# A change to a kernel

A Trainium2 kernel in Tile for eight cores. Each change is traced through the code before it is run; then its result is given, and at the end why.

## The inputs

From the reference program:

~~~python
D_MODEL = 1024
BATCH = 1
SEQ = 512
DEPTH = 2
CTX_LEN = 256
GRID_W = 64
HEAD_DIM = 64
ROPE_THETA = 10000.0
NORM_EPS = 1e-6
MOD_CHUNKS = 6
GLA_HEADS = 4
GLA_DK = 32
GLA_DV = 64
GLA_GATE_RANK = 16
GLA_GATE_TAU = 16.0
GLA_CHUNK = 64
GLA_WIDTH = GLA_HEADS * GLA_DV
SWA_Q_HEADS = 6
SWA_KV_HEADS = 2
SWA_WINDOW = 128
SWA_BLOCK = 128
SWA_WIDTH = SWA_Q_HEADS * HEAD_DIM
GQA_Q_HEADS = 6
GQA_KV_HEADS = 2
GQA_BLOCK = 128
GQA_WIDTH = GQA_Q_HEADS * HEAD_DIM
MIX_WIDTH = GLA_WIDTH + SWA_WIDTH + GQA_WIDTH
IN_SIZES = (
    GLA_HEADS * GLA_DK,
    GLA_HEADS * GLA_DK,
    GLA_WIDTH,
    GLA_WIDTH,
    2 * GLA_GATE_RANK,
    SWA_WIDTH,
    SWA_KV_HEADS * HEAD_DIM,
    SWA_KV_HEADS * HEAD_DIM,
    GQA_WIDTH,
    GQA_KV_HEADS * HEAD_DIM,
    GQA_KV_HEADS * HEAD_DIM,
)
IN_TOTAL = sum(IN_SIZES)
FFN_DIM = 2816
FFN_CONV = 3
kernel_name = "hybrid_gla_swa_gqa_prefix_dit"
_drawn_inputs = setup_float32
def setup_float32(seed: int = 0) -> dict:
    key = jax.random.key(0)
    ks = jax.random.split(key, 24)
    f32 = jnp.float32
    D, L, F = D_MODEL, DEPTH, FFN_DIM
    def nrm(k, shape, scale):
        return jax.random.normal(k, shape, f32) * scale
    return {
        'x': nrm(ks[0], (BATCH, SEQ, D), 1.0),
        'c': nrm(ks[1], (BATCH, D), 1.0),
        'ctx': nrm(ks[2], (BATCH, CTX_LEN, D), 1.0),
        'c_ctx': nrm(ks[3], (D,), 1.0),
        'w_mod': nrm(ks[4], (L, D, MOD_CHUNKS * D), 0.5 * D ** -0.5),
        'b_mod': nrm(ks[5], (L, MOD_CHUNKS * D), 0.01),
        'attn_pre_norm': 1.0 + nrm(ks[6], (L, D), 0.05),
        'attn_post_norm': 1.0 + nrm(ks[7], (L, D), 0.05),
        'ffn_pre_norm': 1.0 + nrm(ks[8], (L, D), 0.05),
        'ffn_post_norm': 1.0 + nrm(ks[9], (L, D), 0.05),
        'w_in': nrm(ks[10], (L, D, IN_TOTAL), D ** -0.5),
        'gla_w_gate': nrm(ks[11], (L, 2, GLA_GATE_RANK, GLA_HEADS * GLA_DK), GLA_GATE_RANK ** -0.5),
        'gla_b_gate': nrm(ks[12], (L, 2, GLA_HEADS * GLA_DK), 0.1),
        'gla_out_norm': 1.0 + nrm(ks[13], (L, GLA_DV), 0.05),
        'swa_sink': nrm(ks[14], (L, SWA_Q_HEADS), 0.5),
        'gqa_q_norm': 1.0 + nrm(ks[15], (L, HEAD_DIM), 0.05),
        'gqa_k_norm': 1.0 + nrm(ks[16], (L, HEAD_DIM), 0.05),
        'w_out': nrm(ks[17], (L, MIX_WIDTH, D), MIX_WIDTH ** -0.5),
        'ffn_w_up': nrm(ks[18], (L, D, 2 * F), D ** -0.5),
        'ffn_conv_w': nrm(ks[19], (L, FFN_CONV, 2 * F), FFN_CONV ** -0.5),
        'ffn_conv_b': nrm(ks[20], (L, 2 * F), 0.01),
        'ffn_w_down': nrm(ks[21], (L, F, D), F ** -0.5),
    }
def setup_float32(seed=0):
    import zlib
    import numpy as np
    out = dict(_drawn_inputs(seed))
    spreads = {}
    factors = {'ffn_post_norm': 2.726,
     'gla_b_gate': 3.56,
     'gla_out_norm': 3.241,
     'swa_sink': 8.0,
     'gqa_q_norm': 8.0,
     'gqa_k_norm': 8.0,
     'ffn_conv_b': 8.0}
    for name, (base, spread) in spreads.items():
        noise = np.random.default_rng([zlib.crc32(name.encode()), seed]).standard_normal(out[name].shape)
        drawn = base * np.exp(spread * noise) if base else spread * noise
        out[name] = jnp.asarray(drawn.astype(out[name].dtype))
    for name, factor in factors.items():
        out[name] = (out[name] * factor).astype(out[name].dtype)
    return out
def setup_inputs():
    return {k: jnp.asarray(v).astype(jnp.bfloat16) for k, v in setup_float32(0).items()}
~~~

## The kernel

This version passes the check below. Parts that the changes do not touch are left out, as marked.

~~~python
import ml_dtypes
import numpy as np
import concourse.bass as bass
from concourse import mybir
BF = mybir.dt.bfloat16
F32 = mybir.dt.float32
ACT = mybir.ActivationFunctionType
ALU = mybir.AluOpType
AXX = mybir.AxisListType.X
CORES = ("core_a", "core_b", "hbm")
GROUP = [list(range(8))]
EPS = 1e-6
# ... lines 13 to 22 left out
def _tables():
    bf = ml_dtypes.bfloat16
    inv = 10000.0 ** (-np.arange(16, dtype=np.float64) / 16)
    rope = np.zeros((8, 96, 2, 64), np.float32)
    rope[:, :, 0, :] = 1.0
    for r in range(8):
        col = np.arange(64)
        ar = np.full((64, 1), float(r)) * inv[None]
        ac = col[:, None] * inv[None]
# ... lines 32 to 47 left out
    mk = np.zeros((96, 2, 96), np.float32)
    s, t = pos[:, None], pos[None, :]
    for d in range(2):
        inc = same & ((s <= t) if d == 0 else (s >= t))
        mid = blk * 32 + (15 if d == 0 else 16)
# ... lines 53 to 58 left out
    cpk = np.zeros((8, 128, 512 + 390 + 192 + 192), np.float32)
    cpk[:, :, 0:512] = mask
    cpk[:, 0:96, 512:902] = tri.reshape(96, 390)
    cpk[:, 0:96, 902:1094] = lk.reshape(96, 192)
    cpk[:, 0:96, 1094:1286] = mk.reshape(96, 192)
    return dict(
        rope=rope.reshape(8, 96, 128),
        cpk=cpk.astype(bf),
        ident=np.eye(128, dtype=np.float32).astype(bf),
    )
def kernel(tc, ins, outs):
    nc = tc.nc
    E = mybir.EngineType
    with (
# ... lines 73 to 85 stand in the diff
        self.cc = self.cm.__enter__()
        self.outs = outs
        self.i = 0
    def send(self, src, pat, kind="repeat"):
        d, sem = self.outs[self.i], self.cc.sems[self.i]
        n = self.cc.remote_dma_broadcast_einops(d, src, remote_sem=sem, **{kind: pat})
        self.cc.wait_inc(sem, n, acquire=[d])
# ... lines 93 to 114 stand in the diff
        return wk.tile(shape, dt, name="f15", tag="f15", bufs=3)
# ... lines 116 to 122 stand in the diff
        SP.dma_start(out=wmod[:, 0, 1024 * c:1024 * c + 1024], in_=ins["w_mod"][0, :, 1024 * c:1024 * c + 1024])
    xb = wk.tile([96, 1024], BF, name="xb", tag="xn", bufs=2)
    S.dma_start(out=xb[0:64, :], in_=ins["x"][0])
    S.dma_start(out=xb[64:96, :], in_=ins["ctx"][0])
    ident = cst.tile([128, 128], BF, name="ident")
    SP.dma_start(out=ident[:], in_=nc.inline_tensor(tb["ident"], name="ident_t")[:, :])
    rows = cst.tile([128, 128], BF, name="rows")
# ... lines 130 to 177 stand in the diff
    qDbd = cst.tile([128, 2, 4, 96], BF, name="qDbd")
# ... lines 179 to 184 stand in the diff
    S.activation(cf[:, 2:4], cf[:, 0:2], ACT.Exp, scale=-1.0)
    S.activation(cf[:, 4:6], cf[:, 2:4], ACT.Ln, bias=1.0)
    V.scalar_tensor_tensor(out=cf[:, 0:2], in0=c_sb[:], scalar=0.0, in1=cf[:, 4:6], op0=ALU.min, op1=ALU.subtract)
    S.activation(cf[:, 6:8], cf[:, 0:2], ACT.Exp)
    V.tensor_tensor(out=sc[:], in0=cf[:, 6:8], in1=c_sb[:], op=ALU.mult)
    def mod_cols(groups, dst):
        pt = one()
        n = 0
        for l, c in groups:
            for k in range(8):
                T.matmul(pt[:, 2 * n:2 * n + 2], lhsT=wmod[:, l, c * 1024 + k * 128:c * 1024 + k * 128 + 128], rhs=sc[:], start=True, stop=True)
                n += 1
# ... lines 197 to 202 stand in the diff
    V.tensor_copy(rT[:], rp[:, 0:128])
    def mod_finish(l, red, which, out):
        c0 = 48 * l + 24 * which
        for j in range(2):
            b = rT[:, c0 + 8 * j:c0 + 8 * j + 8].unsqueeze(2).to_broadcast([128, 8, 2])
# ... lines 208 to 220 stand in the diff
        for n in range(2):
            junk = wk.tile([96, 512], BF, name="junk", tag="junk")
            S.activation(junk[0:nt], x[0:nt, 512 * n:512 * n + 512], ACT.Square, accum_out=ss[0:nt, n:n + 1])
            if n == 0:
                V.tensor_scalar(ss[0:nt, 2:3], ss[0:nt, 0:1], 1.0 / 1024, EPS, op0=ALU.mult, op1=ALU.add)
        rs = wk.tile([96, 1], F32, name="rs", tag="rs", bufs=2)
        S.activation(rs[0:nt], ss[0:nt, 1:2], ACT.Ln, scale=1.0 / 1024, bias=ss[0:nt, 2:3])
        S.activation(rs[0:nt], rs[0:nt], ACT.Exp, scale=-0.5)
        return rs
    def norm_T(nm, nt):
        rs = norm_stat(nm, nt)
# ... lines 232 to 247 stand in the diff
    sb_ = one()
    skv = smr[:, 384:396].rearrange("o (l h q) -> o l h q", l=2, h=2)
    for h in range(2):
# ... lines 251 to 255 left out
    sinks = cst.tile([128, 8], F32, name="sinks")
    V.tensor_copy(sinks[:, 0:7], sb_[:, 0:7])
    V.tensor_copy(sinks[0:64, 7:8], sb_[0:64, 7:8])
    gon = cst.tile([96, 2, 64], BF, name="gon")
    V.tensor_copy(gon[:].rearrange("p l d -> p (l d)"), bc[0:96, 256:384])
    kc = cst.tile([96, 3, 64], F32, name="kc")
    ks = cst.tile([96, 3, 2, 64], F32, name="ks")
    qc = cst.tile([96, 2, 64], F32, name="qc")
    qs = cst.tile([96, 2, 64], F32, name="qs")
    lr = lambda ap: ap.unsqueeze(1).to_broadcast([96, 2, 64])
    V.tensor_copy(kc[:, 0], rope[:, 0])
    V.tensor_tensor(out=kc[:, 1:3], in0=lr(rope[:, 0]), in1=bc[0:96, 128:256].rearrange("p (l d) -> p l d", l=2), op=ALU.mult)
    V.tensor_tensor(out=qc[:], in0=lr(rope[:, 0]), in1=bc[0:96, 0:128].rearrange("p (l d) -> p l d", l=2), op=ALU.mult)
    V.tensor_copy(ks[:, 0], lr(rope[:, 1]))
    for b in range(2):
        sn = rope[:, 1].rearrange("p (a b c) -> p a b c", a=2, b=2)[:, :, b]
        for l in range(2):
            wkn = bc[0:96, 128 + 64 * l:192 + 64 * l].rearrange("p (a b c) -> p a b c", a=2, b=2)[:, :, 1 - b]
            wqn = bc[0:96, 64 * l:64 + 64 * l].rearrange("p (a b c) -> p a b c", a=2, b=2)[:, :, 1 - b]
            for h in range(2):
# ... lines 276 to 284 stand in the diff
        cwv = ins["ffn_conv_w"][:, :, :].rearrange("l t (a n) -> (l t a) n", a=2)
        cbv = ins["ffn_conv_b"][:, :].rearrange("l (a n) -> (l a) n", a=2)
        P.memset(rows2[:], 0.0)
        SP.dma_start(out=rows2[0:16, :], in_=ins["attn_post_norm"].rearrange("l (r q) -> (l r) q", q=128))
        SP.dma_start(out=rows2[16:32, :], in_=ins["ffn_post_norm"].rearrange("l (r q) -> (l r) q", q=128))
        for f in range(3):
            m = 128 if f < 2 else 96
            SP.dma_start(out=rows2[32 + 16 * f:44 + 16 * f, 0:m], in_=cwv[:, bass.ds(pid * 352 + 128 * f, m)])
            SP.dma_start(out=rows2[44 + 16 * f:48 + 16 * f, 0:m], in_=cbv[:, bass.ds(pid * 352 + 128 * f, m)])
    def cwc(l, f, part, tap):
        return 32 + 16 * f + (12 + l * 2 + part if tap == 3 else l * 6 + tap * 2 + part)
# ... lines 296 to 304 left out
        SP.dma_start(out=W["out"][:, 0:2, :], in_=ins["w_out"][l, 0:256, :].rearrange("(k p) n -> p k n", p=128))
# ... lines 306 to 313 left out
    def load_wdn(l, fs, gate=None):
# ... lines 315 to 324 left out
    def gate_matrix(l, j, red):
        c0 = 48 * l + 16 + 24 * j
        gs = wk.tile([128, 8, 2], F32, name="gs", tag="gs", bufs=2)
        gb = wk.tile([128, 8, 2], BF, name="gb", tag="gb", bufs=2)
        V.tensor_tensor(out=gs[:], in0=red, in1=rT[:, c0:c0 + 8].unsqueeze(2).to_broadcast([128, 8, 2]), op=ALU.add)
        V.tensor_tensor(out=gb[:], in0=gs[:], in1=cw[:, 16 * j + 8 * l:16 * j + 8 * l + 8].unsqueeze(2).to_broadcast([128, 8, 2]), op=ALU.mult)
        nt = 96 if l == 0 else 64
        pt = big()
        for k in range(8):
            T.matmul(pt[0:64, 128 * k:128 * k + 128], lhsT=gb[:, k, 0:1].to_broadcast([128, 64]), rhs=ident[:], start=True, stop=True)
            if l == 0:
                T.matmul(pt[64:96, 128 * k:128 * k + 128], lhsT=gb[:, k, 1:2].to_broadcast([128, 32]), rhs=ident[:], start=True, stop=True, tile_position=(0, 64))
        S.copy(GM[l][0:nt, j], pt[0:nt, :])
    def post(l, j, po, nt, dst=None):
        ss = wk.tile([96, 3], F32, name="ss", tag="ss", bufs=2)
        ts = []
        for n in range(2):
            sl = slice(512 * n, 512 * n + 512)
# ... lines 343 to 352 left out
        for n in range(2):
            sl = slice(512 * n, 512 * n + 512)
            o = x[0:nt, sl] if dst is None else dst[n]
            V.scalar_tensor_tensor(out=o, in0=ts[n][0:nt], scalar=rs[0:nt], in1=x[0:nt, sl], op0=ALU.mult, op1=ALU.add)
    def rstd_of(out, ss, scale, n):
        S.activation(out, ss, ACT.Ln, scale=scale, bias=eps[0:n])
        S.activation(out, out, ACT.Exp, scale=-0.5)
    mp1 = cst.tile([128, 96], F32, name="mp1")
    for l in range(2):
        L0 = l == 0
        nt = 96 if L0 else 64
        nb = 3 if L0 else 2
        w = W["in"]
        hT = wk.tile([128, 8, 96], BF, name="hT", tag="hT", bufs=2)
        ptv = ptv0 if L0 else norm_T("a", 96)
        ktl = wk.tile([128, 2, 8, 64], BF, name="ktl", tag="ktl")
# ... lines 369 to 375 stand in the diff
        def projT(out, cols):
            for k in range(8):
                T.matmul(out, lhsT=w[:, k, cols[0]:cols[1]], rhs=hT[:, k, :], start=k == 0, stop=k == 7)
        kv = big()
        for k in range(8):
            T.matmul(kv[0:96, 0:256], lhsT=hT[:, k, :], rhs=w[:, k, 1184:1440], start=k == 0, stop=k == 7)
            T.matmul(kv[0:96, 512:768], lhsT=hT[:, k, :], rhs=w[:, k, 1824:2080], start=k == 0, stop=k == 7)
        kvv = kv[0:96, :].rearrange("p (g c) -> p g c", g=2)
        sq = f15([96, 128])
        S.activation(sq[:], kvv[:, 1, 0:128], ACT.Square)
        v_sb = wk.tile([96, 2, 128], BF, name="v_sb", tag="v_sb")
        S.copy(v_sb[:], kvv[:, :, 128:256])
        coll.send(v_sb[:].rearrange("p g c -> p (g c)"), "R p f -> S R p f")
        rk = wk.tile([96, 2], F32, name="rk", tag="rk")
        V.tensor_reduce(out=rk[:], in_=sq[:].rearrange("p (h d) -> p h d", h=2), axis=AXX, op=ALU.add)
# ... lines 391 to 395 left out
        V.tensor_tensor(out=t1[:], in0=kvv[:, :, 0:128].rearrange("p g (h d) -> p g h d", h=2), in1=kcv, op=ALU.mult)
# ... lines 397 to 403 left out
        V.tensor_tensor(out=k_bf[:, 0], in0=t1[:, 0], in1=t2[:, 0], op=ALU.add)
        V.tensor_tensor(out=t1[:, 1], in0=t1[:, 1], in1=t2[:, 1], op=ALU.add)
        V.tensor_tensor(out=k_bf[:, 1], in0=t1[:, 1], in1=rk[:].unsqueeze(2).to_broadcast([96, 2, 64]), op=ALU.mult)
        def k_out():
            pk = oneb()
            pkv = pk[:, 0:192].rearrange("p (g t) -> p g t", g=2)
            for g in range(2):
                T.transpose(pkv[:, g], k_bf[:, g].rearrange("p h d -> p (h d)"), ident[0:96, 0:96])
            kT = wk.tile([128, 2, 96], BF, name="kT", tag="kT")
# ... lines 413 to 420 stand in the diff
        kvg = one()
# ... lines 422 to 429 stand in the diff
        S.activation(ga[:], ga[:], ACT.Ln, bias=1.0)
        la = wk.tile([96, 256], BF, name="la", tag="la")
# ... lines 432 to 439 stand in the diff
        khe = f15([96, 2, 128])
        S.activation(khe[:].rearrange("p a n -> p (a n)"), kh[0:96, 0:256], ACT.Exp)
        khat = wk.tile([96, 2, 128], BF, name="khat", tag="khat")
        V.tensor_tensor(out=khat[:], in0=khe[:], in1=kvg[0:96, 0:128].unsqueeze(1).to_broadcast([96, 2, 128]), op=ALU.mult)
        bT = one()
# ... lines 445 to 449 left out
        clip = f15([128, 2, 96])
        V.tensor_scalar(clip[:], bTv[:, :, 0:96], 40.0, -40.0, op0=ALU.min, op1=ALU.max)
        gst = wk.tile([128, 8, 2, 2, 65], F32, name="gst", tag="hl")
        coll = Coll(tc, [gst[:].rearrange("p r a b n -> p r (a b n)")])
# ... lines 454 to 465 left out
        V.tensor_tensor(out=gpk[:, :, 0, 64], in0=eI[:, :, 96], in1=eI[:, :, 97], op=ALU.mult)
        V.tensor_copy(gpk[:, :, 1, 64], eI[:, :, 98])
        for d in range(2):
            f, s = (0, 1) if d == 0 else (1, 0)
# ... lines 470 to 489 stand in the diff
                    out=u2[:].rearrange("p h (a b c) -> p h a b c", a=2, b=2)[:, :, :, b],
                    in0=qp.rearrange("p (h a b c) -> p h a b c", h=6, a=2, b=2)[:, :, :, 1 - b],
                    in1=st.rearrange("p (a b c) -> p a b c", a=2, b=2)[:, :, b].unsqueeze(1).to_broadcast([96, 6, 2, 16]),
                    op=ALU.mult)
            ov = q_bf[:, g].rearrange("p q h d -> p h q d")
# ... lines 495 to 509 stand in the diff
            for h in range(2):
                r = slice(64 * h, 64 * h + 64)
                S.copy(qbd_l[r, g, :, h], pqv[r, :, 0:64])
                if L0:
                    S.copy(qbd_c[r, g, :, h], pqv[r, :, 64:96])
        vl = wk.tile([128, 4, 256], BF, name="vl", tag="vl")
        vc = wk.tile([128, 2, 256], BF, name="vc", tag="vc")
        for a in range(2):
            SP.dma_start(out=vl[64 * a:64 * a + 64], in_=vg[:, 0:64, :].rearrange("(b a) p f -> a p b f", a=2)[a])
        for a in range(4):
# ... lines 520 to 525 stand in the diff
        qk = wk.tile([128, 2, 96], F32, name="qk", tag="qk")
        S.activation(qk[:, 0], pqk[:, 0:96], ACT.Copy, scale=32.0 ** -0.5)
# ... lines 528 to 531 left out
        S.activation(eDn[:], clip[:], ACT.Exp, scale=-1.0)
        for h in range(4):
            r = slice(32 * h, 32 * h + 32)
            P.tensor_tensor(out=qDbd[r, :, h, :], in0=eD[r], in1=qk[r, 0].unsqueeze(1).to_broadcast([32, 2, 96]), op=ALU.mult)
        kD = wk.tile([128, 2, 96], BF, name="kD", tag="kD")
        P.tensor_tensor(out=kD[:], in0=eDn[:], in1=qk[:, 1].unsqueeze(1).to_broadcast([128, 2, 96]), op=ALU.mult)
        qI = wk.tile([128, 2, 96], BF, name="qI", tag="qI")
        P.tensor_tensor(out=qI[:], in0=eI[:, :, 0:96], in1=qk[:, 0].unsqueeze(1).to_broadcast([128, 2, 96]), op=ALU.mult)
# ... lines 540 to 542 left out
        def pass1(g):
            negm = wk.tile([128, 5], F32, name="negm", tag="negm", bufs=2)
            st_[g, "negm"] = negm
            if L0:
                s2 = one()
                qc_ = qbd_c[:, g].rearrange("p q h t -> p (q h t)")
                T.matmul(s2[:, 0:256], lhsT=qc_[:, 0:128], rhs=kcs[g], start=True, stop=True)
                T.matmul(s2[0:64, 256:512], lhsT=qc_[:, 128:192], rhs=kcs[g], start=True, stop=True)
            for p in range(3):
                s1 = big()
                lh = qbd_l[:, g, p].rearrange("p h t -> p (h t)")
                T.matmul(s1[:, 512:768], lhsT=lh, rhs=kcs[g], start=True, stop=True)
                T.matmul(s1[:, 0:512], lhsT=lh, rhs=kls[g], start=True, stop=g == 1)
                if g == 0:
                    T.matmul(s1[:, 0:512], lhsT=ident[:], rhs=mask, start=False, stop=True)
                V.tensor_reduce(out=negm[:, p:p + 1], in_=s1[:, 0:768], axis=AXX, op=ALU.max, negate=True)
            if L0:
                V.tensor_reduce(out=negm[:, 3:4], in_=s2[:, 0:256], axis=AXX, op=ALU.max, negate=True)
                V.tensor_reduce(out=negm[0:64, 4:5], in_=s2[0:64, 256:512], axis=AXX, op=ALU.max, negate=True)
        def mid(g):
# ... lines 563 to 593 left out
        def pass2(g):
            PT = wk.tile([128, 6, 3, 2, 64], BF, name="PT", tag="PT", bufs=2)
            st_[g, "PT"] = PT
            dg = st_[g, "dg"]
            for tp in range(3):
                s3 = big()
                for i in range(2):
                    t = 2 * tp + i
                    kk = kls[g][:, 128 * t:128 * t + 128] if t < 4 else kcs[g][:, 128 * (t - 4):128 * (t - 4) + 128]
                    o = s3[:, 512 * i:512 * i + 384]
                    T.matmul(o, lhsT=kk, rhs=qbd_l[:, g].rearrange("p q h t -> p (q h t)"), start=True, stop=False)
                    if g == 0 and t < 4:
                        T.matmul(o, lhsT=mask[:, 128 * t:128 * t + 128], rhs=ident3[:].rearrange("p q t -> p (q t)"), start=False, stop=False)
                    T.matmul(o, lhsT=ones[:], rhs=dg[:].rearrange("p q t -> p (q t)"), start=False, stop=True)
                S.activation(PT[:, 2 * tp:2 * tp + 2].rearrange("p i q h t -> p i (q h t)"), s3[:].rearrange("p (i n) -> p i n", i=2)[:, :, 0:384], ACT.Exp, scale=0.125)
            if L0:
                dgc = st_[g, "dgc"]
                qc_ = qbd_c[:, g].rearrange("p q h t -> p (q h t)")
                PTc = wk.tile([128, 2, 3, 2, 32], BF, name="PTc", tag="PTc", bufs=2)
                st_[g, "PTc"] = PTc
                s4 = one()
                for i in range(2):
                    o = s4[:, 192 * i:192 * i + 192]
                    T.matmul(o, lhsT=kcs[g][:, 128 * i:128 * i + 128], rhs=qc_, start=True, stop=False)
                    T.matmul(o[:, 0:128], lhsT=ones[:], rhs=dgc[:, 0:128], start=False, stop=False)
                    T.matmul(o[:, 128:192], lhsT=ones[0:64, :], rhs=dgc[0:64, 128:192], start=False, stop=True)
                S.activation(PTc[:].rearrange("p i q h t -> p (i q h t)"), s4[:, 0:384], ACT.Exp, scale=0.125)
        mixT = wk.tile([128, 8, 96], BF, name="mixT", tag="mixT")
        def av(g):
# ... lines 623 to 640 left out
            for h in range(2):
                r = slice(64 * h, 64 * h + 64)
# ... lines 643 to 645 left out
                if L0:
                    for t in range(2):
                        T.matmul(po[r, 192:288], lhsT=vc[:, t, 128 * g + 64 * h:128 * g + 64 * h + 64], rhs=PTc[:, t, :, h, :], start=t == 0, stop=t == 1)
            nn = 288 if L0 else 192
            rc = wk.tile([128, 288], F32, name="rc", tag="rc", bufs=2)
            S.activation(rc[:, 0:nn], pd[:, 0:nn], ACT.Ln)
            S.activation(rc[:, 0:nn], rc[:, 0:nn], ACT.Exp, scale=-1.0)
# ... lines 653 to 668 stand in the diff
        S.activation(ra[:], ra[:], ACT.Ln, bias=1.0)
        rwt = wk.tile([96, 256], F32, name="rwt", tag="rwt")
        V.scalar_tensor_tensor(out=ra[:], in0=rr_[0:96, 0:256], scalar=0.0, in1=ra[:], op0=ALU.min, op1=ALU.subtract)
# ... lines 672 to 677 stand in the diff
        V.memset(CT[:, 1, 7], 0.0)
        for i in range(8):
            j = 7 - i
            dst = CT[:, 0, i + 1] if i < 7 else LT[:, 0, 0]
            V.scalar_tensor_tensor(out=dst, in0=CT[:, 0, i], scalar=gst[:, i, 0, 1, 64:65], in1=gst[:, i, 0, 1, 0:64], op0=ALU.mult, op1=ALU.add)
            dst = CT[:, 1, j - 1] if j > 0 else LT[:, 1, 7]
            V.scalar_tensor_tensor(out=dst, in0=CT[:, 1, j], scalar=gst[:, j, 1, 1, 64:65], in1=gst[:, j, 1, 1, 0:64], op0=ALU.mult, op1=ALU.add)
        for i in range(7):
            j = 7 - i
            V.scalar_tensor_tensor(out=LT[:, 0, i + 1], in0=LT[:, 0, i], scalar=gst[:, i, 0, 0, 64:65], in1=gst[:, i, 0, 0, 0:64], op0=ALU.mult, op1=ALU.add)
            V.scalar_tensor_tensor(out=LT[:, 1, j - 1], in0=LT[:, 1, j], scalar=gst[:, j, 1, 0, 64:65], in1=gst[:, j, 1, 0, 0:64], op0=ALU.mult, op1=ALU.add)
        En = wk.tile([128, 2, 3, 64], F32, name="En", tag="En")
        for d in range(2):
            f, s = (0, 1) if d == 0 else (1, 0)
            V.tensor_copy(En[:, d, f].unsqueeze(1), LT[:, d, bass.ds(pid, 1), :])
# ... lines 693 to 711 stand in the diff
                T.matmul(og[32 * b:32 * b + 32, 0:256], lhsT=qI[:, d, 32 * b:32 * b + 32], rhs=Sbd[:, d, b], start=d == 0, stop=False, skip_group_check=True)
        for d in range(2):
            for h in range(4):
                T.matmul(og[0:nt, 64 * h:64 * h + 64], lhsT=attm[:, d, h, 0:nt], rhs=vg_bf[:, 64 * h:64 * h + 64], start=False, stop=d == 1, skip_group_check=True)
        osq = f15([96, 256])
        S.activation(osq[0:nt], og[0:nt, 0:256], ACT.Square)
        ro = wk.tile([96, 4], F32, name="ro", tag="ro")
        V.tensor_reduce(out=ro[0:nt], in_=osq[0:nt].rearrange("p (h d) -> p h d", h=4), axis=AXX, op=ALU.add)
        rstd_of(ro[0:nt], ro[0:nt], 1.0 / 64, nt)
        oy = f15([96, 4, 64])
# ... lines 722 to 744 stand in the diff
        if L0:
# ... lines 746 to 759 stand in the diff
        S.preload_act_table(ACT.Silu)
        if L0:
            mod_cols([(1, c) for c in (0, 1, 3, 4, 2, 5)], mp1[:])
            gate_matrix(0, 1, mr1[:, 48:64].rearrange("p (k s) -> p k s", k=8))
            mg2 = f3([128, 8, 96])
            coll = Coll(tc, [mg2[:]])
            coll.send(mp1[:], "R p f -> S p R f")
        N = 769 if L0 else 512
        act = wk.tile([128, 3, 8, 96], BF, name="act", tag="PT", bufs=2)
        ad = wk.tile([128, 3, 8, 96], BF, name="ad", tag="PT", bufs=2)
        ms = (128, 128, 96)
        coll = Coll(tc, [ad[0:ms[f], f, :, 0:nt] for f in range(3)])
# ... lines 772 to 802 stand in the diff
        def down(f, r, n):
            m = ms[f]
            return T.matmul(pf[0:nt, 512 * n:512 * n + 512], lhsT=ad[0:m, f, r, 0:nt], rhs=W["dn"][0:m, f, r, 512 * n:512 * n + 512], start=f == 0 and r == 0, stop=f == 2 and r == 7)
        if L0:
            mr2 = cst.tile([128, 96], F32, name="mr2")
            V.tensor_reduce(out=mr2[:], in_=mg2[:].rearrange("p r f -> p f r"), axis=AXX, op=ALU.add)
            mod_finish(1, mr2[:, 0:32].rearrange("p (a k s) -> p a k s", a=2, k=8), 0, AB[1][0])
            mod_finish(1, mr2[:, 32:64].rearrange("p (a k s) -> p a k s", a=2, k=8), 1, AB[1][1])
            gate_matrix(1, 0, mr2[:, 64:80].rearrange("p (k s) -> p k s", k=8))
# ... lines 812 to 817 left out
        for n in range(2):
            for r in range(8):
                mm = down(2, r, n)
# ... lines 821 to 827 left out
    coll = Coll(tc, [xg[:, 0], xg[:, 1]])
# ... lines 829 to 832 left out
        SP.dma_start(out=outs[0][0].rearrange("(r p) f -> p r f", r=8)[:, :, 512 * n:512 * n + 512], in_=xg[:, n])
~~~

## The check

Each version is built for the chip and then run in the instruction-level simulator with its race detector on. The run must end, and the outputs must be finite and agree with the reference within bounds. A version can fail by a data race, a semaphore race, a deadlock, NaN or inf, wrong values, a read of memory that it has not written, or a refusal by the build. The simulator fills memory that was never written with NaN and refuses most reads of bytes that still belong to an earlier tile. Tile gives a tile its slot at its first write; tiles of one tag take their slots in the order in which the code first writes them, while other ready work may be reordered; a deadlock over slots is found when the kernel is built. The race detector takes semaphore waits and drains, with what follows from them, as order. Queue order serves between TensorE's matmuls and transposes, except in the row-tile case below; on another engine it does not order a compute instruction's write after an earlier compute instruction's read, whatever the distance. It also counts as data races, when nothing orders them, two engines on one PSUM bank and 32-partition quadrant, reads included; two matmuls from different row tiles of one tiling mode into one bank and quadrant; and two Pool instructions in which different Q7 cores both read or both write the same 16 partitions, the cores being counted from each operand's start partition. A wait on an engine's compute instruction covers its earlier compute instructions. Most reads of SBUF or PSUM bytes last written under another tensor's name are refused, padding included.

## Change 1, to the kernel above

~~~diff
--- before.py
+++ after.py
@@ -73,13 +73,12 @@
         tc.sbuf_pool(name="cst", bufs=1) as cst,
         tc.sbuf_pool(name="wts", bufs=1) as wts,
         tc.sbuf_pool(name="wk", bufs=1) as wk,
-        tc.psum_pool(name="ps2", bufs=2) as ps2,
-        tc.psum_pool(name="ps1", bufs=4) as ps1,
+        tc.psum_pool(name="ps", bufs=1) as ps,
         nc.allow_low_precision(reason="bf16 operands, fp32 accumulation"),
     ):
         pid = nc.partition_id()
         with tc.manual_schedule(engines={E.PE, E.Activation, E.DVE, E.Pool, E.SP}):
-            _body(tc, nc, pid, ins, outs, cst, wts, wk, ps2, ps1)
+            _body(tc, nc, pid, ins, outs, cst, wts, wk, ps)
 class Coll:
     def __init__(self, tc, outs):
         self.cm = tc.collective(replica_groups=GROUP, shared_outs=outs, sems=len(outs))
@@ -93,22 +92,29 @@
         self.i += 1
         if self.i == len(self.outs):
             self.cm.__exit__(None, None, None)
-def _body(tc, nc, pid, ins, outs, cst, wts, wk, ps2, ps1):
+def _body(tc, nc, pid, ins, outs, cst, wts, wk, ps):
     V, S, P, T = nc.vector, nc.scalar, nc.gpsimd, nc.tensor
     SP = nc.sync
     tb = _tables()
     def big():
-        return ps2.tile([128, 1024], F32, name="big", tag="big")
+        return ps.tile([128, 1024], F32, name="big", tag="big", bufs=2, offset=0)
     def one():
-        return ps1.tile([128, 512], F32, name="one", tag="one")
+        return ps.tile([128, 512], F32, name="one", tag="one", bufs=4, offset=8192)
     def oneb():
-        return ps1.tile([128, 1024], BF, name="oneb", tag="one")
+        return ps.tile([128, 1024], BF, name="oneb", tag="one", bufs=4, offset=8192)
+    def bigx():
+        return ps.tile([128, 1024], F32, name="bigx", tag="bigx", bufs=2, offset=8192)
     def after(dma, on):
         tc.add_manual_dep(
             dma.ins, on.ins.name,
             mybir.DependencyInfo(mybir.DependencyClass.Sync, mybir.DependencyReason.DATA),
             reason="pace the load",
         )
+    mark = cst.tile([1, 64], F32, name="mark")
+    marks = [0]
+    def marker():
+        marks[0] += 1
+        return P.memset(mark[:, marks[0]:marks[0] + 1], 0.0)
     def f3(shape, dt=F32):
         return wk.tile(shape, dt, name="f3", tag="f3", bufs=3)
     def f15(shape, dt=F32):
@@ -116,7 +122,7 @@
     S.preload_act_table_set(NLE)
     c_sb = cst.tile([128, 2], BF, name="c_sb")
     SP.dma_start(out=c_sb[:, 0:1], in_=ins["c"][0, :].rearrange("(p o) -> p o", o=1))
-    S.dma_start(out=c_sb[:, 1:2], in_=ins["c_ctx"][:].rearrange("(p o) -> p o", o=1))
+    SP.dma_start(out=c_sb[:, 1:2], in_=ins["c_ctx"][:].rearrange("(p o) -> p o", o=1))
     wd_all = wts.tile([128, 24 * 1024], BF, name="wmod", tag="wd")
     wmod = wd_all[:, 0:12288].rearrange("p (l n) -> p l n", l=2)
     for c in range(2):
@@ -130,48 +136,41 @@
     SP.dma_start(out=rows[0:96, :], in_=ins["b_mod"].rearrange("l (r q) -> (l r) q", q=128))
     SP.dma_start(out=rows[96:112, :], in_=ins["attn_pre_norm"].rearrange("l (r q) -> (l r) q", q=128))
     SP.dma_start(out=rows[112:128, :], in_=ins["ffn_pre_norm"].rearrange("l (r q) -> (l r) q", q=128))
+    smr = cst.tile([1, 396], BF, name="smr")
+    SP.dma_start(out=smr[:, 0:128], in_=ins["gqa_q_norm"].rearrange("(o l) d -> o (l d)", o=1))
+    SP.dma_start(out=smr[:, 128:256], in_=ins["gqa_k_norm"].rearrange("(o l) d -> o (l d)", o=1))
+    SP.dma_start(out=smr[:, 256:384], in_=ins["gla_out_norm"].rearrange("(o l) d -> o (l d)", o=1))
+    SP.dma_start(out=smr[:, 384:396], in_=ins["swa_sink"].rearrange("(o l) d -> o (l d)", o=1))
     W = {}
     def load_win(l, pieces, gate=None):
         if pieces[0] == 0:
             W["in"] = wts.tile([128, 8, 2080], BF, name="w_in", tag="w_in")
-        parts = [(1184, 1440), (1824, 2080), (128, 464), (464, 800), (800, 1184), (1440, 1824), (0, 128)]
+        parts = [(1184, 1440), (1824, 2080), (128, 464), (464, 800), (1440, 1824), (800, 1184), (0, 128)]
         src = ins["w_in"][l].rearrange("(k p) n -> p k n", p=128)
         for i in pieces:
             a, b = parts[i]
             d = SP.dma_start(out=W["in"][:, :, a:b], in_=src[:, :, a:b])
             if gate is not None:
                 after(d, gate)
-    load_win(0, [0, 1])
     rope = cst.tile([96, 2, 64], F32, name="rope")
-    S.dma_start(out=rope[:].rearrange("p a d -> p (a d)"), in_=nc.inline_tensor(tb["rope"], name="rope_t")[bass.ds(pid, 1), :, :].rearrange("o p f -> (o p) f"))
+    SP.dma_start(out=rope[:].rearrange("p a d -> p (a d)"), in_=nc.inline_tensor(tb["rope"], name="rope_t")[bass.ds(pid, 1), :, :].rearrange("o p f -> (o p) f"))
     cpk = cst.tile([128, 1286], BF, name="cpk")
-    S.dma_start(out=cpk[:], in_=nc.inline_tensor(tb["cpk"], name="cpk_t")[bass.ds(pid, 1), :, :].rearrange("o p f -> (o p) f"))
+    SP.dma_start(out=cpk[:], in_=nc.inline_tensor(tb["cpk"], name="cpk_t")[bass.ds(pid, 1), :, :].rearrange("o p f -> (o p) f"))
     mask = cpk[:, 0:512]
     tri = cpk[0:96, 512:902].rearrange("p (a n) -> p a n", a=2)
     lk = cpk[0:96, 902:1094].rearrange("p (a n) -> p a n", a=2)
     mk = cpk[0:96, 1094:1286].rearrange("p (a n) -> p a n", a=2)
-    smr = cst.tile([1, 396], BF, name="smr")
-    S.dma_start(out=smr[:, 0:128], in_=ins["gqa_q_norm"].rearrange("(o l) d -> o (l d)", o=1))
-    S.dma_start(out=smr[:, 128:256], in_=ins["gqa_k_norm"].rearrange("(o l) d -> o (l d)", o=1))
-    S.dma_start(out=smr[:, 256:384], in_=ins["gla_out_norm"].rearrange("(o l) d -> o (l d)", o=1))
-    S.dma_start(out=smr[:, 384:396], in_=ins["swa_sink"].rearrange("(o l) d -> o (l d)", o=1))
+    load_win(0, [0])
     wg = []
     for l in range(2):
         t = cst.tile([33, 256], BF, name=f"wg{l}")
         V.memset(t[:], 0.0)
         wg.append(t)
-    for l in range(2):
-        for dd in range(2):
-            SP.dma_start(out=wg[l][16 * dd:16 * dd + 16, 128 * dd:128 * dd + 128], in_=ins["gla_w_gate"][l, dd])
-        SP.dma_start(out=wg[l][32:33, :], in_=ins["gla_b_gate"][l:l + 1].rearrange("o a n -> o (a n)"))
     eps = cst.tile([128, 1], F32, name="eps")
     V.memset(eps[:], EPS)
     ones = cst.tile([128, 128], BF, name="ones")
     V.memset(ones[:], 1.0)
     x = cst.tile([96, 1024], F32, name="x")
-    mp0 = cst.tile([128, 32], F32, name="mp0")
-    mg0 = cst.tile([128, 8, 32], F32, name="mg0")
-    coll = Coll(tc, [mg0[:]])
     qbd_l = cst.tile([128, 2, 3, 2, 64], BF, name="qbd_l")
     qbd_c = cst.tile([128, 2, 3, 2, 32], BF, name="qbd_c")
     zT = cst.tile([33, 96], BF, name="zT")
@@ -179,6 +178,14 @@
     Sbd = cst.tile([128, 2, 3, 256], BF, name="Sbd")
     ident3 = cst.tile([128, 3, 128], BF, name="ident3")
     GM = [cst.tile([96, 2, 1024], BF, name=f"GM{l}") for l in range(2)]
+    P.memset(qbd_l[:], 0.0)
+    P.memset(qbd_c[:], 0.0)
+    V.memset(zT[32:33, :], 1.0)
+    P.memset(qDbd[:], 0.0)
+    P.memset(Sbd[:], 0.0)
+    mp0 = cst.tile([128, 32], F32, name="mp0")
+    mg0 = cst.tile([128, 8, 32], F32, name="mg0")
+    coll = Coll(tc, [mg0[:]])
     sc = cst.tile([128, 2], BF, name="sc")
     cf = cst.tile([128, 8], F32, name="cf")
     S.activation(cf[:, 0:2], c_sb[:], ACT.Abs)
@@ -197,6 +204,8 @@
         S.copy(dst, pt[:, 0:2 * n])
     mod_cols([(0, 0), (0, 1)], mp0[:])
     coll.send(mp0[:], "R p f -> S p R f")
+    mk0 = marker()
+    V.tensor_copy(x[:], xb[:])
     rT = cst.tile([128, 128], F32, name="rT")
     rp = oneb()
     T.transpose(rp[:, 0:128], rows[:], ident[:])
@@ -208,13 +217,12 @@
             V.tensor_tensor(out=out[:, 1 - j], in0=red[:, j], in1=b, op=ALU.add)
         wv = rT[:, 96 + 16 * which + 8 * l:104 + 16 * which + 8 * l].unsqueeze(2).to_broadcast([128, 8, 2])
         V.scalar_tensor_tensor(out=out[:, 0], in0=out[:, 0], scalar=1.0, in1=wv, op0=ALU.add, op1=ALU.mult)
+    load_win(0, [1, 2, 3, 4, 5], gate=mk0)
+    for l in range(2):
+        for dd in range(2):
+            SP.dma_start(out=wg[l][16 * dd:16 * dd + 16, 128 * dd:128 * dd + 128], in_=ins["gla_w_gate"][l, dd])
+        SP.dma_start(out=wg[l][32:33, :], in_=ins["gla_b_gate"][l:l + 1].rearrange("o a n -> o (a n)"))
     AB = [[cst.tile([128, 2, 8, 2], F32, name=f"AB{l}{w}") for w in range(2)] for l in range(2)]
-    V.tensor_copy(x[:], xb[:])
-    V.memset(qbd_l[:], 0.0)
-    V.memset(qbd_c[:], 0.0)
-    V.memset(zT[32:33, :], 1.0)
-    P.memset(qDbd[:], 0.0)
-    P.memset(Sbd[:], 0.0)
     V.tensor_copy(ident3[:], ident[:].unsqueeze(1).to_broadcast([128, 3, 128]))
     def norm_stat(nm, nt):
         ss = wk.tile([96, 3], F32, name="ss", tag="ss", bufs=2)
@@ -232,16 +240,23 @@
         xn = wk.tile([96, 1024], BF, name="xn", tag="xn", bufs=2)
         V.tensor_scalar(xn[0:nt, 0:640], x[0:nt, 0:640], rs[0:nt], None, op0=ALU.mult)
         S.activation(xn[0:nt, 640:1024], x[0:nt, 640:1024], ACT.Copy, scale=rs[0:nt])
-        pt = oneb()
-        ptv = pt[:, 0:768].rearrange("p (k t) -> p k t", k=8)
-        for k in range(8):
-            T.transpose(ptv[:, k, 0:nt], xn[0:nt, 128 * k:128 * k + 128], ident[0:nt, 0:nt])
-        return ptv
-    def modulate(ptv, ab, hT, ctx, ks):
-        for k in ks:
-            V.tensor_scalar(hT[:, k, 0:64], ptv[:, k, 0:64], ab[:, 0, k, 0:1], ab[:, 1, k, 0:1], op0=ALU.mult, op1=ALU.add)
+        pts = []
+        for a, b in ((0, 5), (5, 8)):
+            pt = oneb()
+            ptv = pt[:, 0:96 * (b - a)].rearrange("p (k t) -> p k t", k=b - a)
+            for k in range(a, b):
+                T.transpose(ptv[:, k - a, 0:nt], xn[0:nt, 128 * k:128 * k + 128], ident[0:nt, 0:nt])
+            pts.append(ptv)
+        return pts
+    def modulate(pts, ab, hT, ctx):
+        for k in range(5, 8):
+            S.activation(hT[:, k, 0:64], pts[1][:, k - 5, 0:64], ACT.Identity, scale=ab[:, 0, k, 0:1], bias=ab[:, 1, k, 0:1])
             if ctx:
-                S.activation(hT[:, k, 64:96], ptv[:, k, 64:96], ACT.Identity, scale=ab[:, 0, k, 1:2], bias=ab[:, 1, k, 1:2])
+                S.activation(hT[:, k, 64:96], pts[1][:, k - 5, 64:96], ACT.Identity, scale=ab[:, 0, k, 1:2], bias=ab[:, 1, k, 1:2])
+        tmp = f3([128, 5, 96])
+        for sl, n, j in ((slice(0, 64), 64, 0), (slice(64, 96), 32, 1))[0:2 if ctx else 1]:
+            V.tensor_tensor(out=tmp[:, :, sl], in0=pts[0][:, :, sl], in1=ab[:, 0, 0:5, j:j + 1].to_broadcast([128, 5, n]), op=ALU.mult)
+            V.tensor_tensor(out=hT[:, 0:5, sl], in0=tmp[:, :, sl], in1=ab[:, 1, 0:5, j:j + 1].to_broadcast([128, 5, n]), op=ALU.add)
     ptv0 = norm_T("a", 96)
     bc = one()
     T.matmul(bc[0:96, 0:384], lhsT=ones[0:1, 0:96], rhs=smr[:, 0:384], start=True, stop=True)
@@ -276,9 +291,8 @@
                 V.tensor_tensor(out=ks[:, 1 + l, h].rearrange("p (a b c) -> p a b c", a=2, b=2)[:, :, b], in0=sn, in1=wkn, op=ALU.mult)
             V.tensor_tensor(out=qs[:, l].rearrange("p (a b c) -> p a b c", a=2, b=2)[:, :, b], in0=sn, in1=wqn, op=ALU.mult)
     mr0 = cst.tile([128, 2, 8, 2], F32, name="mr0")
-    got_mod = V.tensor_reduce(out=mr0[:].rearrange("p a k s -> p (a k s)"), in_=mg0[:].rearrange("p r f -> p f r"), axis=AXX, op=ALU.add)
+    V.tensor_reduce(out=mr0[:].rearrange("p a k s -> p (a k s)"), in_=mg0[:].rearrange("p r f -> p f r"), axis=AXX, op=ALU.add)
     mod_finish(0, mr0, 0, AB[0][0])
-    load_win(0, [2, 3, 4, 5, 6], gate=got_mod)
     rows2 = cst.tile([80, 128], BF, name="rows2")
     cw = cst.tile([128, 80], F32, name="cw")
     def load_rows2():
@@ -369,7 +383,7 @@
         ktc = wk.tile([128, 2, 8, 32], BF, name="ktc", tag="ktc")
         vg = nc.dram_tensor(f"vg{l}", [8, 96, 256], BF)
         coll = Coll(tc, [vg[:, :, :], ktl[:], ktc[:]])
-        modulate(ptv, AB[l][0], hT, True, range(8))
+        modulate(ptv, AB[l][0], hT, True)
         def proj(out, cols):
             for k in range(8):
                 T.matmul(out, lhsT=hT[:, k, :], rhs=w[:, k, cols[0]:cols[1]], start=k == 0, stop=k == 7)
@@ -413,8 +427,6 @@
             S.copy(kT[:], pkv[:])
             coll.send(kT[:, :, 0:64], "R k g p -> S k g R p")
             coll.send(kT[:, :, 64:96], "R k g p -> S k g R p")
-        if L0:
-            k_out()
         pz = one()
         projT(pz[0:32, 0:96], (768, 800))
         S.copy(zT[0:32, :], pz[0:32, 0:96])
@@ -422,8 +434,9 @@
         proj(kvg[0:96, 0:384], (128, 512))
         gr = one()
         T.matmul(gr[0:96, 0:256], lhsT=zT[:], rhs=wg[l][:], start=True, stop=True)
-        if not L0:
-            k_out()
+        k_out()
+        rr_ = one()
+        proj(rr_[0:96, 0:256], (512, 768))
         ga = f15([96, 256])
         S.activation(ga[:], gr[0:96, 0:256], ACT.Abs)
         S.activation(ga[:], ga[:], ACT.Exp, scale=-1.0)
@@ -432,8 +445,6 @@
         V.scalar_tensor_tensor(out=la[:], in0=gr[0:96, 0:256], scalar=0.0, in1=ga[:], op0=ALU.min, op1=ALU.subtract)
         vg_bf = wk.tile([96, 256], BF, name="vg_bf", tag="vg_bf")
         S.copy(vg_bf[:], kvg[0:96, 128:384])
-        rr_ = one()
-        proj(rr_[0:96, 0:256], (512, 768))
         kh = one()
         for d in range(2):
             T.matmul(kh[0:96, 128 * d:128 * d + 128], lhsT=lk[:, d], rhs=la[:, 128 * d:128 * d + 128], start=True, stop=True)
@@ -470,20 +481,20 @@
             V.scalar_tensor_tensor(out=gpk[:, d, 0, 0:64], in0=Sb[:, f, d], scalar=eI[:, d, 96 + s:97 + s], in1=Sb[:, s, d], op0=ALU.mult, op1=ALU.add)
         coll.send(gpk[:].rearrange("p a b n -> p (a b n)"), "R p f -> S p R f")
         qg = big()
+        proj(qg[0:96, 512:896], (1440, 1824))
+        sqq = f15([96, 384])
+        S.activation(sqq[:], qg[0:96, 512:896], ACT.Square)
         proj(qg[0:96, 0:384], (800, 1184))
-        proj(qg[0:96, 512:896], (1440, 1824))
         q_bf = wk.tile([96, 2, 3, 2, 64], BF, name="q_bf", tag="q_bf")
         rq = wk.tile([96, 6], F32, name="rq", tag="rq")
-        us = []
-        for g in range(2):
+        V.tensor_reduce(out=rq[:], in_=sqq[:].rearrange("p (h d) -> p h d", h=6), axis=AXX, op=ALU.add)
+        rstd_of(rq[:], rq[:], 1.0 / 64, 96)
+        for g in (1, 0):
             qp = qg[0:96, 512 * g:512 * g + 384]
             ct = rope[:, 0] if g == 0 else qc[:, l]
             st = rope[:, 1] if g == 0 else qs[:, l]
             u1 = f3([96, 6, 64])
             u2 = wk.tile([96, 6, 64], F32, name="qu2", tag="f15", bufs=3)
-            if g == 1:
-                sqq = f15([96, 384])
-                S.activation(sqq[:], qp, ACT.Square)
             V.tensor_tensor(out=u1[:], in0=qp.rearrange("p (h d) -> p h d", h=6), in1=ct.unsqueeze(1).to_broadcast([96, 6, 64]), op=ALU.mult)
             for b in range(2):
                 V.tensor_tensor(
@@ -495,15 +506,13 @@
             if g == 0:
                 V.tensor_tensor(out=ov, in0=u1[:].rearrange("p (h q) d -> p h q d", h=2), in1=u2[:].rearrange("p (h q) d -> p h q d", h=2), op=ALU.add)
             else:
-                V.tensor_reduce(out=rq[:], in_=sqq[:].rearrange("p (h d) -> p h d", h=6), axis=AXX, op=ALU.add)
-                rstd_of(rq[:], rq[:], 1.0 / 64, 96)
                 V.tensor_tensor(out=u1[:], in0=u1[:], in1=u2[:], op=ALU.add)
                 V.tensor_tensor(out=ov, in0=u1[:].rearrange("p (h q) d -> p h q d", h=2), in1=rq[:].rearrange("p (h q) -> p h q", h=2).unsqueeze(3).to_broadcast([96, 2, 3, 64]), op=ALU.mult)
             pq = oneb()
             pqv = pq[:, 0:288].rearrange("p (c t) -> p c t", c=3)
             for c in range(3):
                 T.transpose(pqv[:, c], q_bf[:, g, c].rearrange("p h d -> p (h d)"), ident[0:96, 0:96])
-            if g == 0:
+            if g == 1:
                 pqk = one()
                 projT(pqk[:, 0:96], (0, 128))
                 projT(pqk[:, 96:192], (128, 256))
@@ -520,6 +529,7 @@
             SP.dma_start(out=vc[32 * a:32 * a + 32], in_=vg[:, 64:96, :].rearrange("(b a) p f -> a p b f", a=4)[a])
         if L0:
             load_rows2()
+            load_win(0, [6])
             load_wmod(0, 2, 6)
             load_wmod(1, 0, 6)
         load_wout(l)
@@ -653,16 +663,6 @@
             V.tensor_tensor(out=mixT[:, 2 + 3 * g:5 + 3 * g, 0:64], in0=po[:, 0:192].rearrange("p (q t) -> p q t", q=3), in1=rc[:, 0:192].rearrange("p (q t) -> p q t", q=3), op=ALU.mult)
             if L0:
                 V.tensor_tensor(out=mixT[:, 2 + 3 * g:5 + 3 * g, 64:96], in0=po[:, 192:288].rearrange("p (q t) -> p q t", q=3), in1=rc[:, 192:288].rearrange("p (q t) -> p q t", q=3), op=ALU.mult)
-        pass1(0)
-        mid(0)
-        attm = wk.tile([96, 2, 4, 96], BF, name="attm", tag="attm")
-        for d in range(2):
-            pa = one()
-            T.matmul(pa[0:96, 0:384], lhsT=kD[:, d], rhs=qDbd[:, d].rearrange("p h t -> p (h t)"), start=True, stop=True)
-            V.tensor_tensor(out=attm[:, d], in0=pa[0:96, 0:384].rearrange("p (h t) -> p h t", h=4), in1=mk[:, d].unsqueeze(1).to_broadcast([96, 4, 96]), op=ALU.mult)
-        pass1(1)
-        pass2(0)
-        mid(1)
         ra = f15([96, 256])
         S.activation(ra[:], rr_[0:96, 0:256], ACT.Abs)
         S.activation(ra[:], ra[:], ACT.Exp, scale=-1.0)
@@ -672,6 +672,21 @@
         S.activation(ra[:], ra[:], ACT.Exp)
         V.tensor_tensor(out=rwt[:], in0=rr_[0:96, 0:256], in1=ra[:], op=ALU.mult)
         P.tensor_tensor(out=rwt[:].rearrange("p (h d) -> p h d", h=4), in0=rwt[:].rearrange("p (h d) -> p h d", h=4), in1=gon[:, l].unsqueeze(1).to_broadcast([96, 4, 64]), op=ALU.mult)
+        pass1(1)
+        mid(1)
+        if L0:
+            mod_cols([(0, 3), (0, 4), (0, 2), (0, 5)], mp1[:, 0:64])
+            mg1 = f3([128, 8, 64])
+            coll = Coll(tc, [mg1[:]])
+            coll.send(mp1[:, 0:64], "R p f -> S p R f")
+        pass1(0)
+        mid(0)
+        pass2(1)
+        attm = wk.tile([96, 2, 4, 96], BF, name="attm", tag="attm")
+        for d in range(2):
+            pa = one()
+            T.matmul(pa[0:96, 0:384], lhsT=kD[:, d], rhs=qDbd[:, d].rearrange("p h t -> p (h t)"), start=True, stop=True)
+            V.tensor_tensor(out=attm[:, d], in0=pa[0:96, 0:384].rearrange("p (h t) -> p h t", h=4), in1=mk[:, d].unsqueeze(1).to_broadcast([96, 4, 96]), op=ALU.mult)
         CL = wk.tile([128, 2, 2, 8, 64], F32, name="CL", tag="ct")
         CT, LT = CL[:, 0], CL[:, 1]
         V.memset(CT[:, 0, 0], 0.0)
@@ -693,19 +708,21 @@
             if L0:
                 V.tensor_copy(En[:, d, 2].unsqueeze(1), CT[:, d, bass.ds(pid, 1), :])
             V.scalar_tensor_tensor(out=En[:, d, s], in0=En[:, d, f], scalar=eI[:, d, 96 + f:97 + f], in1=Sb[:, f, d], op0=ALU.mult, op1=ALU.add)
+        pass2(0)
         for h in range(4):
             r = slice(32 * h, 32 * h + 32)
             S.copy(Sbd[r, :, 0:nb, 64 * h:64 * h + 64], En[r, :, 0:nb])
-        av(0)
-        pass2(1)
-        if L0:
-            mod_cols([(0, 3), (0, 4), (0, 2), (0, 5)], mp1[:, 0:64])
-            mg1 = f3([128, 8, 64])
-            coll = Coll(tc, [mg1[:]])
-            coll.send(mp1[:, 0:64], "R p f -> S p R f")
+        if L0:
             cp = oneb()
             T.transpose(cp[:, 0:80], rows2[:], ident[0:80, 0:80])
             V.tensor_copy(cw[:], cp[:, 0:80])
+        if L0:
+            mr1 = cst.tile([128, 64], F32, name="mr1")
+            V.tensor_reduce(out=mr1[:], in_=mg1[:].rearrange("p r f -> p f r"), axis=AXX, op=ALU.add)
+            mod_finish(0, mr1[:, 0:32].rearrange("p (a k s) -> p a k s", a=2, k=8), 1, AB[0][1])
+        av(1)
+        if L0:
+            gate_matrix(0, 0, mr1[:, 32:48].rearrange("p (k s) -> p k s", k=8))
         og = one()
         for b in range(nb):
             for d in range(2):
@@ -722,23 +739,18 @@
         V.tensor_tensor(out=oy[0:nt], in0=og[0:nt, 0:256].rearrange("p (h d) -> p h d", h=4), in1=ro[0:nt].unsqueeze(2).to_broadcast([nt, 4, 64]), op=ALU.mult)
         mg = wk.tile([96, 256], BF, name="mg", tag="mg")
         V.tensor_tensor(out=mg[0:nt], in0=oy[0:nt].rearrange("p h d -> p (h d)"), in1=rwt[0:nt], op=ALU.mult)
-        av(1)
+        av(0)
         pm = oneb()
         pmv = pm[:, 0:192].rearrange("p (c t) -> p c t", c=2)
         for c in range(2):
             T.transpose(pmv[:, c, 0:nt], mg[0:nt, 128 * c:128 * c + 128], ident[0:nt, 0:nt])
         S.copy(mixT[:, 0:2, 0:nt], pmv[:, :, 0:nt])
         load_wup(l)
-        if L0:
-            mr1 = cst.tile([128, 64], F32, name="mr1")
-            V.tensor_reduce(out=mr1[:], in_=mg1[:].rearrange("p r f -> p f r"), axis=AXX, op=ALU.add)
-            mod_finish(0, mr1[:, 0:32].rearrange("p (a k s) -> p a k s", a=2, k=8), 1, AB[0][1])
-            gate_matrix(0, 0, mr1[:, 32:48].rearrange("p (k s) -> p k s", k=8))
         pr = big()
-        for ks_, ns in (((2, 3, 4, 0, 1), (0, 1)), ((5, 6, 7), (0,)), ((5, 6, 7), (1,))):
+        for ks_, ns in (((5, 6, 7, 0, 1), (0, 1)), ((2, 3, 4), (0,)), ((2, 3, 4), (1,))):
             for k in ks_:
                 for n in ns:
-                    T.matmul(pr[0:nt, 512 * n:512 * n + 512], lhsT=mixT[:, k, 0:nt], rhs=W["out"][:, k, 512 * n:512 * n + 512], start=k == 2, stop=k == 7)
+                    T.matmul(pr[0:nt, 512 * n:512 * n + 512], lhsT=mixT[:, k, 0:nt], rhs=W["out"][:, k, 512 * n:512 * n + 512], start=k == 5, stop=k == 4)
         post(l, 0, pr, nt)
         h2 = wk.tile([128, 8, 96], BF, name="hT", tag="hT", bufs=2)
         hl = wk.tile([128, 8, 8, 64], BF, name="hl", tag="hl")
@@ -746,14 +758,13 @@
             hc = wk.tile([128, 8, 257], BF, name="hc", tag="ct")
             P.memset(hc[:, :, 0:1], 0.0)
             hcv = hc[:, :, 1:257].rearrange("p k (r f) -> p k r f", r=8)
-            coll = Coll(tc, [hl[:, 0:4], hcv[:, 0:4], hl[:, 4:8], hcv[:, 4:8]])
+            coll = Coll(tc, [hl[:, 5:8], hcv[:, 5:8], hl[:, 0:5], hcv[:, 0:5]])
         else:
-            coll = Coll(tc, [hl[:, 0:4], hl[:, 4:8]])
+            coll = Coll(tc, [hl[:, 5:8], hl[:, 0:5]])
             load_wdn(l, [0])
         ptv = norm_T("f", nt)
-        for kh_ in range(2):
-            sl = slice(4 * kh_, 4 * kh_ + 4)
-            modulate(ptv, AB[l][1], h2, L0, range(4 * kh_, 4 * kh_ + 4))
+        modulate(ptv, AB[l][1], h2, L0)
+        for sl in (slice(5, 8), slice(0, 5)):
             coll.send(h2[:, sl, 0:64], "R p k f -> S p k R f")
             if L0:
                 coll.send(h2[:, sl, 64:96], "R p k f -> S p k R f")
@@ -772,31 +783,34 @@
         first_up = None
         for f in range(3):
             m = ms[f]
-            us = [big(), big()]
-            for ks_ in ((0, 1, 2, 3), (4, 5, 6, 7)) if f == 0 else (range(8),):
+            us = [bigx(), bigx()] if f == 1 else [big(), big()]
+            for ks_ in ((5, 6, 7), (0, 1, 2, 3, 4)) if f == 0 else ((5, 6, 7, 0, 1, 2, 3, 4),):
                 for part in range(2):
                     for k in ks_:
                         lw = W["up"][:, k, 352 * part + 128 * f:352 * part + 128 * f + m]
-                        mm = T.matmul(us[part][0:m, 0:512], lhsT=lw, rhs=hl[:, k].rearrange("p r t -> p (r t)"), start=k == 0, stop=k == 7)
+                        mm = T.matmul(us[part][0:m, 0:512], lhsT=lw, rhs=hl[:, k].rearrange("p r t -> p (r t)"), start=k == 5, stop=k == 4)
                         if L0:
-                            T.matmul(us[part][0:m, 512:769], lhsT=lw, rhs=hc[:, k, :], start=k == 0, stop=k == 7)
+                            T.matmul(us[part][0:m, 512:769], lhsT=lw, rhs=hc[:, k, :], start=k == 5, stop=k == 4)
                         last_up = mm
             if f == 0:
                 load_wdn(l, [0, 1, 2] if L0 else [1, 2], gate=last_up)
+            acs = []
+            tap = lambda part, t: cw[0:m, cwc(l, f, part, t):cwc(l, f, part, t) + 1]
             for part in range(2):
-                u = us[part]
                 ac = f3([128, 769])
-                w0, w1, w2, wb = [cw[0:m, cwc(l, f, part, t):cwc(l, f, part, t) + 1] for t in range(4)]
-                S.activation(ac[0:m, 0:N], u[0:m, 0:N], ACT.Identity, scale=w1, bias=wb)
-                V.scalar_tensor_tensor(out=ac[0:m, 1:N], in0=u[0:m, 0:N - 1], scalar=w0, in1=ac[0:m, 1:N], op0=ALU.mult, op1=ALU.add)
-                V.scalar_tensor_tensor(out=ac[0:m, 0:N - 1], in0=u[0:m, 1:N], scalar=w2, in1=ac[0:m, 0:N - 1], op0=ALU.mult, op1=ALU.add)
-                if part == 0:
-                    sa = wk.tile([128, 769], BF, name="sa", tag="f15", bufs=3)
-                    S.activation(sa[0:m, 0:N], ac[0:m, 0:N], ACT.Silu)
-                else:
-                    V.tensor_tensor(out=act[0:m, f, :, 0:64], in0=ac[0:m, 0:512].rearrange("p (r t) -> p r t", r=8), in1=sa[0:m, 0:512].rearrange("p (r t) -> p r t", r=8), op=ALU.mult)
-                    if L0:
-                        V.tensor_tensor(out=act[0:m, f, :, 64:96], in0=ac[0:m, 513:769].rearrange("p (r t) -> p r t", r=8), in1=sa[0:m, 513:769].rearrange("p (r t) -> p r t", r=8), op=ALU.mult)
+                S.activation(ac[0:m, 0:N], us[part][0:m, 0:N], ACT.Identity, scale=tap(part, 1), bias=tap(part, 3))
+                acs.append(ac)
+            for part in range(2):
+                u, ac = us[part], acs[part]
+                V.scalar_tensor_tensor(out=ac[0:m, 1:N], in0=u[0:m, 0:N - 1], scalar=tap(part, 0), in1=ac[0:m, 1:N], op0=ALU.mult, op1=ALU.add)
+                V.scalar_tensor_tensor(out=ac[0:m, 0:N - 1], in0=u[0:m, 1:N], scalar=tap(part, 2), in1=ac[0:m, 0:N - 1], op0=ALU.mult, op1=ALU.add)
+            sa = wk.tile([128, 769], BF, name="sa", tag="f15", bufs=3)
+            S.activation(sa[0:m, 0:N], acs[0][0:m, 0:N], ACT.Silu)
+            ac = acs[1]
+            M = P if f < 2 else V
+            M.tensor_tensor(out=act[0:m, f, :, 0:64], in0=ac[0:m, 0:512].rearrange("p (r t) -> p r t", r=8), in1=sa[0:m, 0:512].rearrange("p (r t) -> p r t", r=8), op=ALU.mult)
+            if L0:
+                M.tensor_tensor(out=act[0:m, f, :, 64:96], in0=ac[0:m, 513:769].rearrange("p (r t) -> p r t", r=8), in1=sa[0:m, 513:769].rearrange("p (r t) -> p r t", r=8), op=ALU.mult)
             coll.send(act[0:m, f, :, 0:nt], "R p S t -> S p R t", kind="rearrange")
         S.preload_act_table_set(NLE)
         pf = big()
~~~

### Trace

1. The diff, hunk by hunk:
- Pools: `ps2`/`ps1` become one pool `ps`. `big` has 2 slots at offset 0, `one` has 4 at 8192, and new `bigx` has 2 at 8192. `mark` [1,64] and `marker()` are new.
- `c_ctx`, `rope`, `cpk` and `smr` move from the Activation queue to SP.
- `parts` entries 4 and 5 swap. `load_win(0, [0, 1])` becomes `[0]`, then `[1, 2, 3, 4, 5]` gated by `mk0`. The gated `[2, 3, 4, 5, 6]` goes away, and `[6]` appears inside the layer loop.
- `wg` loads, memsets, the `mg0` collective and `x` copy move.
- `norm_T` returns two PSUM tiles; `modulate` splits 5/3 between Vector and Scalar.
- `k_out` and `rr_` move.
- The q loop runs `(1, 0)`, with `sqq` and `rq` before it; `pqk` is made at `g == 1`.
- Attention runs group 1 first. `ra`, `mod_cols`, `mg1`, `cp`, `mr1` and `gate_matrix` move.
- Output projection and up projection orders change; the `h2` sends use slices 5:8 and 0:5.
- FFN taps split; the product goes to Pool for f < 2; `bigx` serves f = 1.

2. PSUM space. `big`: 2 × 4096 bytes = 0 to 8192, banks 0 to 3. `one`: 4 × 2048 = 8192 to 16384, banks 4 to 7. `bigx`: 2 × 4096 over the same banks 4 to 7. The total is 16 KiB, the size the Trainium skill's PSUM page gives per partition. Does `bigx` overwrite a live `one` tile? At f = 1 the latest `one` tiles are those of `norm_T("f")` and, in layer 0, of `mod_cols` with six groups. Both have their last readers (`modulate`, `S.copy(dst, ...)`) earlier in code order, and none is read afterwards. How the pool orders overlapping offsets is not printed, so no fault can be shown here.

3. `marker()`: the first call gives index 1 and writes `mark[:, 1:2]`, inside 64 columns. One partition of SBUF on Pool is legal. Nobody reads `mark`. `after(d, mk0)` adds a Sync dependency of each DMA on that memset, which itself waits on none of these gated DMAs. No cycle is visible.

4. Weight pieces of `W["in"]`, layer 0. The list is now 0:(1184,1440), 1:(1824,2080), 2:(128,464), 3:(464,800), 4:(1440,1824), 5:(800,1184), 6:(0,128). `load_win(0, [0])` creates the tile, since `pieces[0] == 0`, and writes 1184:1440. `load_win(0, [1, 2, 3, 4, 5], gate=mk0)` starts with 1, so it keeps the tile and writes 1824:2080, 128:464, 464:800, 1440:1824 and 800:1184. Before the loop, columns 128 to 2079 are written and 0 to 127 are not.

5. Readers in code order for l = 0. `kv` reads 1184:1440 and 1824:2080. `pz` reads 768:800. `kvg` reads 128:512. `rr_` reads 512:768. `qg` reads 1440:1824 and 800:1184. All of these are covered.

6. The q loop. Its first trip is g = 1, and in it `if g == 1:` runs `pqk = one()`, then `projT(pqk[:, 0:96], (0, 128))` and `projT(pqk[:, 96:192], (128, 256))`. The first takes `lhsT=w[:, k, 0:128]` for k = 0 to 7, with `w = W["in"]`. Who has written those columns by then?

The only printed call that names piece 6 is `load_win(0, [6])`. It stands after the loop, after the `vl` and `vc` DMAs and after `load_rows2()`. The old gated call that held piece 6 stood before the layer loop and is removed.

Could dependency tracking still put the load first? The language tracks RAW, WAR and WAW from the order in which instructions are traced. The matmuls come first and the DMA second, so the recorded edge is a WAR: the DMA waits for the matmuls. The order is therefore fixed the wrong way. The tile is the first of tag `w_in` in this kernel, so columns 0:128 hold bytes that were never written. On every core, in layer 0, eight matmuls take them as the stationary operand.

7. Downstream of step 6: `pqk[:, 0:96]` feeds `qk[:, 0]`, then `qDbd` and `qI`, then `og` and the mixer. NaN-filled bytes would go on to `mixT` and the output if the read itself were allowed. `load_win(0, [6])` then fills columns that layer 0 has finished with.

8. `modulate`. For k = 5 to 7, `pts[1][:, k - 5]` gives indices 0 to 2, matching the second tile's three blocks. `tmp` is [128,5,96] from `f3`, with columns 0:64 and 64:96 each written before being read. The Vector multiplies take one PSUM input and one SBUF input, as the PSUM page demands. The shapes hold.

9. Chain starts. Output projection: `start=k == 5, stop=k == 4` over 5, 6, 7, 0, 1, then 2, 3, 4. The first matmul per half has k = 5 and the last has k = 4. Up projection at f = 0: (5, 6, 7), then (0, 1, 2, 3, 4), with 5 first and 4 last. At 512:769 the `hc` columns lie in a second bank of the 4096-byte tile, so its `start` leaves the first bank's bits alone. These are correct.

10. FFN product on Pool for f < 2: `ac`, `sa` and `act` are SBUF tiles, so the ban on PSUM for GpSimd is kept. `acs` holds two `f3` tiles and `sa` one `f15` tile, within three slots each. `sa` is read only by the product. That closes.

11. `mr1` and gate order. `mg1`'s reduce comes after its send, `cp` writes `cw` before `gate_matrix(0, 0, ...)` reads `cw`, and `load_rows2` comes earlier in the loop. `rT` is written before the loop. `smr` is loaded before `bc` reads it. No fault here.

12. Weighing. The riskiest unresolved piece is the `bigx` overlap, which depends on unprinted pool behaviour. The read of `w[:, k, 0:128]` in step 6 is certain on every schedule, because the traced order makes the load wait for it, and it occurs early in layer 0. The forecast is a failure there, by reading weight columns not yet written, with NaN as the consequence if that read is let through.

Verdict before the run: it reads memory that it has not written, or goes out of bounds (chance of passing: 4 in 100).

### Result

The version read memory that it had not written, or went out of bounds.

~~~text
concourse.bass_interp.WorkerFailure: Worker process crashed during simulation: 1 (exit code 1), 2 (exit code 1), 3 (exit code 1), 4 (exit code 1), 5 (exit code 1), 6 (exit code 1), 7 (exit code 1), 8 (exit code 1)
Worker 1 raised RuntimeError: Attempt to read data for sbuf tensor w_in_141 (id: 15) accessed memory that's uninitialized
(The other workers' errors are in this exception's `raised`, and on stderr.)
~~~

## Trying a fix

Step 6 of the trace found this fault. The message's `w_in_141` is the tile of `W["in"]`, read by `projT(pqk[:, 0:96], (0, 128))` before `load_win(0, [6])` fills columns 0:128. Piece 6 rejoins the gated call, the last printed one before the layer loop.

~~~diff
--- before.py
+++ after.py
@@ -218,5 +218,5 @@
         wv = rT[:, 96 + 16 * which + 8 * l:104 + 16 * which + 8 * l].unsqueeze(2).to_broadcast([128, 8, 2])
         V.scalar_tensor_tensor(out=out[:, 0], in0=out[:, 0], scalar=1.0, in1=wv, op0=ALU.add, op1=ALU.mult)
-    load_win(0, [1, 2, 3, 4, 5], gate=mk0)
+    load_win(0, [1, 2, 3, 4, 5, 6], gate=mk0)
     for l in range(2):
         for dd in range(2):
@@ -530,5 +530,4 @@
         if L0:
             load_rows2()
-            load_win(0, [6])
             load_wmod(0, 2, 6)
             load_wmod(1, 0, 6)
~~~

All seven pieces are now written in code order before any layer 0 projection, so the matmuls on columns 0:128 wait for their load. The patch adds no tile and no DMA, and `mk0` waits on no later load. What the early stop may have hidden remains: `bigx` over the `one` slots, the Pool products and the reordered attention. The kernel did get through the build, so a slot deadlock is unlikely, and the printed orders and chain starts hold. Chance of passing: 80 in 100.

The patched version passed the check.

The run confirms that the order of load and reader was the fault and shows no second one; it was simulated, not run on a chip. The patch cures it. Beyond what the read needs it adds only the gate of piece 6 on `mk0`, which the other pieces of that call have as well. It gives up the late place of piece 6, which now stands ahead of the `wg` loads. `load_win(0, [6])` before `qg = big()` in layer 0 should also do; no run tested that.

## Why change 1 failed

By the language, Tile draws dependencies from the order in which instructions are traced, so a load traced after a read of its target follows that read and cannot feed it. In the original kernel the gated list `[2, 3, 4, 5, 6]` before the layer loop put the load of columns 0:128 ahead of their reader. The failing order would harm a chip too: the matmuls would use whatever those SBUF bytes held, and the later load would not redo them (not run).

The trace in hindsight. The forecast was right. Step 6 decided it, building on the column count of step 4; both hold. The read was refused in layer 0, so NaN propagation as in step 7 was not reached.

Step 8 passes over one case: "`tmp` is [128,5,96] from `f3`, with columns 0:64 and 64:96 each written before being read" holds in layer 0, while for `h2` in layer 1 `modulate` is called with `L0` False, so 64:96 is neither written nor read there. No harm follows.

The doubt over `bigx` in step 2 is settled too: Tile keeps the first writes of tiles that overlap by offset in program order, each waiting for the last use of the earlier tiles on its bytes. The patched version keeps `bigx` and passed.

To carry over. When a load is moved later or a reader earlier in a Tile kernel, list for each column range the traced position of its load and of its first reader: a load traced after the reader waits for it and does not feed it.
